# A change to a kernel

A Trainium2 kernel in raw Bass. Each change is traced through the code before it is run; then its result is given, and at the end why.

## The inputs

From the reference program:

~~~python
D_MODEL = 1024
BATCH = 1
SEQ = 512
DEPTH = 1
DEC_BATCH = 8
DEC_SEQ = 8
PAST_LEN = 4096
PAGE_SIZE = 128
CONV_CH = D_MODEL // 2
CONV_WIDTH = 31
N_HEADS = 8
HEAD_DIM = (D_MODEL // 2) // N_HEADS
ATT_W = N_HEADS * HEAD_DIM
N_IDX_HEADS = 8
IDX_DIM = 64
IDX_TOPK_MAX = 256
Q_BLOCK = 128
N_GROUPS = 4
EXPERTS_PER_GROUP = 8
N_EXPERTS = N_GROUPS * EXPERTS_PER_GROUP
TOP_K_IN_GROUP = 2
D_EXPERT = D_MODEL // 4
PLE_DIM = 256
LN_EPS = 1e-5
DEEPNORM_ALPHA = (2.0 * DEPTH) ** 0.25
DEEPNORM_BETA = (8.0 * DEPTH) ** -0.25
IDX_SCALE = (N_IDX_HEADS * IDX_DIM) ** -0.5
IN_SIZES = (CONV_CH, CONV_CH, ATT_W, ATT_W, ATT_W, N_IDX_HEADS * IDX_DIM, IDX_DIM, N_IDX_HEADS, D_MODEL, D_MODEL)
IN_COLS = sum(IN_SIZES)
IN_SPLITS = tuple(int(c) for c in np.cumsum(IN_SIZES)[:-1])
kernel_name = 'hybrid_conv_dsa_hmoe_deepnorm_step'
~~~

The reference program's inputs, by name, type and shape:

~~~text
x_prompt: float32 [1, 512, 1024]
x_sample: float32 [8, 8, 1024]
cache_k: float32 [1, 320, 128, 8, 64]
cache_v: float32 [1, 320, 128, 8, 64]
cache_kidx: float32 [1, 320, 128, 64]
state_conv: float32 [1, 8, 30, 512]
page_table: int32 [8, 32]
p_prompt: float32 [1, 1, 512, 256]
p_sample: float32 [1, 8, 8, 256]
ln0_g: float32 [1024]
ln0_b: float32 [1024]
w_in: float32 [1, 1024, 5192]
b_gate: float32 [1, 2048]
conv_w: float32 [1, 31, 512]
conv_b: float32 [1, 512]
lnc_g: float32 [1, 512]
lnc_b: float32 [1, 512]
w_conv_out: float32 [1, 512, 1024]
w_attn_out: float32 [1, 512, 1024]
w_o: float32 [1, 1024, 1024]
ln1_g: float32 [1, 1024]
ln1_b: float32 [1, 1024]
w_rg: float32 [1, 1024, 4]
b_rg: float32 [1, 4]
w_re: float32 [1, 1024, 32]
b_re: float32 [1, 32]
w_eg: float32 [1, 32, 1024, 256]
w_eu: float32 [1, 32, 1024, 256]
w_ed: float32 [1, 32, 256, 1024]
w_pg: float32 [1, 1024, 1024]
w_pp: float32 [1, 256, 1024]
ln2_g: float32 [1, 1024]
ln2_b: float32 [1, 1024]
~~~

## The kernel

This version passes the check below. Parts that the changes do not touch are left out, as marked.

~~~python
from contextlib import ExitStack
import numpy as np
import concourse.bass as bass
from concourse import mybir
F32 = mybir.dt.float32
I32 = mybir.dt.int32
U32 = mybir.dt.uint32
ALU = mybir.AluOpType
ACT = mybir.ActivationFunctionType
AX = mybir.AxisListType
P = 128
D = 1024
KC = D // P
NP = 512
NB, NQ = 8, 8
NS = NB * NQ
N = NP + NS
PT = NP // P
TILES = [(t * P, P) for t in range(PT)] + [(NP, NS)]
NT = len(TILES)
H, HD = 8, 64
CC = H * HD // P
CW = 31
PRE = CW - 1
PAGES, PG, NPOOL = 32, 128, 320
PAST = PAGES * PG
HALF = PAST // 2
WORK = HALF + NQ // 2
TOPS = 256
TOPP = 128
NG, EG, NE, F = 4, 8, 32, 256
FC = F // P
PLE = 256
EPS = 1e-5
GQ = 4
NGR = NS // GQ
KEYS = TOPS + NS
ALPHA = 2.0 ** 0.25
ISC = float((H * HD) ** -0.5)
ASC = float(HD ** -0.5)
NEG = -3.0e38
TAKEN = -3.3e38
CUT = -3.2e38
FAR = -1.0e30
C_A, C_B, C_Q, C_K, C_V, C_QI, C_KI, C_GC, C_GA = 0, 512, 1024, 1536, 2048, 2560, 3072, 3144, 4168
GW = 256
WSLOTS = 3
RING = 4
KXS = 4
KXP = 8
BLK = 64
NOVER = (2 * N - NE) // (BLK + 1)
NBLK = NE + NOVER
XR = 6
YR = 4
def block_order():
    order, e, o = [], 0, 0
    while e < NE or o < NOVER:
        for _ in range(2 if e < NE - 2 else 1):
            if e < NE:
                order.append(("base", e))
                e += 1
        if o < NOVER:
            order.append(("over", o))
            o += 1
    return order
BLOCKS = block_order()
POS = {b: p for p, b in enumerate(BLOCKS)}
def block_id(p):
    kind, n = BLOCKS[p]
    return n if kind == "base" else NE + n
# ... lines 72 to 96 left out
    at, col, parts = 0, {}, []
# ... lines 98 to 102 left out
CONST, CCOL = constants()
UNITS = PT * H
def schedule():
    jobs = []
# ... lines 107 to 113 left out
    jobs += [("scn",), ("scnew",)]
    jobs += [("kxT", 1, p, s) for p in range(KXP) for s in range(2)]
    jobs += [("sc", i, c, b) for c in range(4) for b in range(4) for i in range(2)]
    for g in range(2):
        jobs += [("qiP", g, c) for c in range(2)]
    jobs += [("kiP",)] + [("kw", t) for t in range(PT)]
    for kind in "kq":
        for g in range(2):
            for c in range(2):
                jobs += [(kind + "P", g, c), (kind + "S", g, c)]
    jobs += [("ktok", t) for t in range(NT)]
    for g in range(2):
        jobs += [("v", g, t) for t in range(NT)]
    jobs += [("state", s) for s in range(2)]
    for kind in "ba":
        for g in range(2):
            for c in range(2):
                jobs += [(kind + "P", g, c), (kind + "S", g, c)]
    for g in range(4):
        for c in range(2):
            jobs += [("gcP", g, c), ("gcS", g, c)]
    jobs += [("offs",)]
    jobs += [("pi", t, h) for t in range(1, PT) for h in range(H)]
    jobs += [("ncS",), ("ncP",)]
# ... lines 138 to 148 left out
    for kind in ("cb", "ab"):
# ... lines 150 to 162 left out
JOBS = schedule()
NUM = {j: n for n, j in enumerate(JOBS)}
def after(*job):
    return NUM[job] + 1
TKINDS = ("pi", "qk", "cbP", "cbS", "abP", "abS", "wo", "pg", "pp")
TNUM = {}
for _j in JOBS:
    if _j[0] in TKINDS:
        TNUM[_j] = len(TNUM)
TJOBS = list(TNUM)
TR = 4
TAKEN_AT = {}
for _j in TJOBS:
    if _j[0] != "qk":
        TAKEN_AT[_j] = len(TAKEN_AT) + 1
LN_ORDER = [PT] + list(range(PT))
WGROUPS = ([(C_QI + g * GW, GW, ("qiS", g), ("qiP", g, 1)) for g in range(2)]
           + [(C_KI, 72, ("kiS",), ("kw", PT - 1))]
           + [(C_K + g * GW, GW, ("kP", g, 0), ("kS", g, 1)) for g in range(2)]
           + [(C_Q + g * GW, GW, ("qP", g, 0), ("qS", g, 1)) for g in range(2)]
           + [(C_V + g * GW, GW, ("v", g, 0), ("v", g, NT - 1)) for g in range(2)]
           + [(C_B + g * GW, GW, ("bP", g, 0), ("bS", g, 1)) for g in range(2)]
           + [(C_A + g * GW, GW, ("aP", g, 0), ("aS", g, 1)) for g in range(2)]
           + [(C_GC + g * GW, GW, ("gcP", g, 0), ("gcS", g, 1)) for g in range(4)]
           + [(C_GA + g * GW, GW, ("gaP", g, 0), ("gaS", g, 1)) for g in range(4)]
           + [(g * GW, GW, ("cbP", g, 0), ("cbS", g, 1), "w_conv_out") for g in range(4)]
           + [(g * GW, GW, ("abP", g, 0), ("abS", g, 1), "w_attn_out") for g in range(4)]
           + [(g * GW, GW, ("wo", g, 0), ("wo", g, NT - 1), "w_o") for g in range(4)])
for _g in range(4):
    WGROUPS += [(_g * GW, GW, ("pg", _g, 0), ("pg", _g, NT - 1), "w_pg"), (_g * GW, GW, ("pp", _g, 0), ("pp", _g, NT - 1), "w_pp")]
GROUP_AT = {g[2]: n for n, g in enumerate(WGROUPS)}
ROOT_BEFORE = {("hT", PT, 0): 0, ("qiS", 0): 1, ("kxT", 0, 0, 0): 2, ("kxT", 0, 2, 0): 3, ("kxT", 0, 4, 0): 4}
INDEXER_GROUP = {"qiS": 0, "qiP": 0, "kiS": 2, "kiP": 2, "kw": 2}
def hold(eng, passed, signal, value):
    eng.wait_ge(signal, value)
    eng.sem_inc(passed, 1)
def program(nc, I, O, S):
    ctx = ExitStack()
    with ctx:
        KB = 256
        arena = ctx.enter_context(nc.sbuf_tensor("arena", [P, 207 * KB + 128], F32))
        top = [0]
        def view(at, shape):
            n = int(np.prod(shape))
            ap = arena[:, at:at + n]
            if len(shape) == 2:
                ap = ap.rearrange("p (a b) -> p a b", b=shape[1])
            elif len(shape) == 3:
                ap = ap.rearrange("p (a b c) -> p a b c", b=shape[1], c=shape[2])
            elif len(shape) == 4:
                ap = ap.rearrange("p (a b c d) -> p a b c d", b=shape[1], c=shape[2], d=shape[3])
            return ap
        def take(*shape):
            at = top[0]
            top[0] += (int(np.prod(shape)) + 7) // 8 * 8
            assert top[0] <= 207 * KB + 128, (shape, top[0] / KB)
            return view(at, shape)
        def sem(name):
            return ctx.enter_context(nc.semaphore(name))
        cst = take(CONST.shape[1])
        C = {k: cst[:, a:a + n] for k, (a, n) in CCOL.items()}
# ... lines 224 to 229 left out
        gate = take(NT, 2)
        ht_at = top[0]
        hT = take(KC, N)
        wring = take(WSLOTS, KC, GW)
        x_at = top[0]
        mixT = take(KC, N)
        gluP = take(CC, PRE + NP)
        gluS = take(CC, NB, PRE + NQ)
        convo = take(CC, N)
        ki_at = top[0]
        kiT = [take(4, PAGES, PG // 2), view(ki_at - 4 * PAGES * PG // 2, (4, PAGES, PG // 2))]
        assert ki_at - 4 * PAGES * PG // 2 >= x_at + 2 * P * HD // KXP
        q_at = top[0]
        qT = take(CC, N)
# ... lines 244 to 252 left out
        ktok = take(2, H * HD)
# ... lines 254 to 265 left out
        cvec = take(CC, 34)
# ... lines 267 to 273 left out
        gs = take(CC, NS)
        offs_at = top[0]
        offs = take(2, NS).bitcast(I32)
        bias = take(KEYS)
# ... lines 278 to 296 left out
        assert 4 * 2 * H * HD <= KC * N and x_at + KC * N + 4 * 2 * H * HD <= ki_at
        def kv(g, u):
            return kv_odd[u // 4][:, u % 4, :] if g % 2 else kv_even[:, u, :]
        qz = view(q_at + 2 * CC * N, (NS, CC, H))
        assert NS * CC * H <= PT * H * HD
        hres = view(ki_at, (NT, D))
        gaT = view(q_at, (KC, N))
        assert q_at + 2 * CC * N <= q_at + KC * N
        oT = view(q_at + 2 * CC * N + NT * H * HD, (CC, N))
        lng1 = view(q_at, (D,))
        lnb1 = view(q_at + D, (D,))
        ctok = view(x_at + KC * N, (2, 512))
        csig = view(x_at + KC * N + 1024, (CC, N))
        def region(at, end):
            at = [at]
            def get(*shape):
                a = at[0]
                at[0] += int(np.prod(shape))
                assert at[0] <= end, (shape, at[0], end)
                return view(a, shape)
            return get
# ... lines 318 to 324 left out
        def up_weights(e):
            return e[:, 0:2 * KC * F].rearrange("p (k h c) -> p k h c", k=KC, h=2)
        def down_weights(e):
            return e[:, 2 * KC * F:].rearrange("p (c d) -> p c d", c=FC)
# ... lines 329 to 367 left out
        PS = [ctx.enter_context(nc.psum_tensor(f"ps{i}", [P, 512], F32)) for i in range(8)]
        const_in = sem("const_in")
        vec_in = sem("vec_in")
# ... lines 371 to 377 left out
        full = sem("full")
        drained = sem("drained")
# ... lines 380 to 386 left out
        kt_out = [sem("kt_out0"), sem("kt_out1")]
        taken = sem("taken")
        glu_ready = sem("glu_ready")
# ... lines 390 to 392 left out
        qz_clear = sem("qz_clear")
        qz_ready = sem("qz_ready")
        vpad_ready = sem("vpad_ready")
        max_ready = sem("max_ready")
        exp_done = sem("exp_done")
        p_ready = sem("p_ready")
        conv_ready = sem("conv_ready")
        cnorm_ready = sem("cnorm_ready")
        csilu_ready = sem("csilu_ready")
        idx_ready = sem("idx_ready")
        kv_in = [sem(f"kv_in{i}") for i in range(2 * GQ)]
        ps_clear = sem("ps_clear")
        k_turned = sem("k_turned")
# ... lines 406 to 461 left out
        def _(sp):
# ... lines 463 to 467 left out
            def load_x(i):
                t = LN_ORDER[i]
                at, rows = TILES[t]
                src = I["x_prompt"][at:at + rows, :] if t < PT else I["x_sample"]
                sp.dma_start(xt[0:rows, i % 2, :], src).then_inc(x_in[i % 2], 16)
            def load_w(n):
                if n >= WSLOTS:
                    sp.wait_ge(full, after(*WGROUPS[n - WSLOTS][3]))
                at, cols = WGROUPS[n][:2]
                if len(WGROUPS[n]) == 4:
                    src = I["w_in"].rearrange("(p k) c -> p k c", k=KC)
                elif WGROUPS[n][4] == "w_pg":
                    src = I["w_pg"].rearrange("(p k) c -> p k c", k=KC)
                else:
                    src = I[WGROUPS[n][4]].rearrange("(k p) c -> p k c", p=P)
                sp.dma_start(wring[:, n % WSLOTS, 0:src.shape[1], 0:cols], src[:, :, at:at + cols]).then_inc(w_in_[n % WSLOTS], 16)
            def load_expert(e):
                s = e % 3
                sp.dma_start(eset[s][:, 0:2 * KC * F], I["w_gu"][e * P:(e + 1) * P, :]).then_inc(up_in[s], 16)
                sp.dma_start(eset[s][:, 2 * KC * F:], I["w_dn"][e * P:(e + 1) * P, :]).then_inc(down_in[s], 16)
# ... lines 488 to 491 left out
            for i, t in enumerate(LN_ORDER):
# ... lines 493 to 495 left out
                if i + 2 < NT:
                    load_x(i + 2)
            sp.dma_start(O["conv_s"][:, 0:PRE - NQ, :], I["state"].rearrange("(b r) c -> b r c", b=NB)[:, NQ:, :]).then_inc(stdone, 16)
            for n in range(WSLOTS, len(WGROUPS)):
                if WGROUPS[n][2] == ("abP", 0, 0):
# ... lines 501 to 529 left out
            def load_y(t):
                at, rows = TILES[t]
                sp.dma_start(ytok[0:rows, t % 3].rearrange("p j d -> p (j d)"),
                             S["ypair"].rearrange("(n j) d -> n (j d)", j=2)[at:at + rows, :]).then_inc(yt_in[t % 3], 16)
# ... lines 534 to 547 left out
            for t in range(2):
                sp.wait_ge(h_out[t], 16 * (3 - t))
            sp.wait_ge(kt_out[0], 48)
            sp.wait_ge(kt_out[1], 32)
        @block.gpsimd
        def _(pl):
            nc.gpsimd.memset(bias, 0.0).then_inc(vpad_ready, 1)
            pl.wait_ge(vpad_ready, 1)
            nc.gpsimd.memset(vtok[NS:P, PT, :], 0.0).then_inc(vpad_ready, 1)
            pl.wait_ge(vpad_ready, 2)
            pl.dma_start(pgi, I["pt_cols"]).then_inc(pages_in, 16)
            pl.wait_ge(pages_in, 16)
            for j in range(KXP):
                nc.gpsimd.tensor_scalar(kxi[:, :, j], pgi, KXP, j, ALU.mult, ALU.add).then_inc(kxi_ready, 1)
            pl.wait_ge(kxi_ready, KXP)
            src = I["cache_kidx"].rearrange("a (j r) d -> (a j) (r d)", j=KXP)
# ... lines 564 to 568 left out
                        pl.wait_ge(full, after("kxT", o // KXP, o % KXP, 1))
                    pl.indirect_dma_start(kx[m % KXS], None, src,
                                          bass.IndirectOffsetOnAxis(ap=kxi[:, i, j:j + 1], axis=0)
                                          ).then_inc(kx_in[m % KXS], 16)
            pl.wait_ge(full, after("sc", 1, 3, 3))
            nc.gpsimd.memset(gluP[:, :, 0:PRE], 0.0).then_inc(glu_ready, 1)
            pl.wait_ge(drained, after("offs"))
            def gather_keys(g):
                if g >= 2:
                    pl.wait_ge(pv_done, g - 1)
                for j in range(GQ):
                    for t in range(2):
                        n = g * GQ + j
                        pl.indirect_dma_start(kv(g, 2 * j + t), None, I["kv"],
                                              bass.IndirectOffsetOnAxis(ap=offs[:, t, n:n + 1], axis=0)
                                              ).then_inc(kv_in[g % 2 * GQ + j], 16)
            gather_keys(0)
            pl.wait_ge(full, after("pv", UNITS - 1))
            pl.wait_ge(st_out, 16 * 2 * NT)
            nc.gpsimd.memset(qz, 0.0).then_inc(qz_clear, 1)
            pl.wait_ge(drained, after("cbS", 3, 1))
            for g in range(1, NGR):
                gather_keys(g)
            pl.wait_ge(wr_in, 48)
            nc.gpsimd.memset(fill, 2 * N).then_inc(fill_set, 1)
            pl.wait_ge(fill_set, 1)
            pl.dma_start(S["pairs"].rearrange("(s i) o -> s (i o)", s=BLK), fill[0:BLK]).then_inc(filled, 16)
# ... lines 596 to 601 left out
            pl.wait_ge(full, after("pT", NT - 1))
            nc.gpsimd.memset(xg, 0.0).then_inc(xg_clear, 1)
            pl.wait_ge(xg_clear, 1)
            pl.wait_ge(scattered, 32 * NT)
# ... lines 606 to 608 left out
            def load_over(i):
                if i:
                    pl.wait_ge(y_full, POS[("over", i - 1)] + 1)
                else:
                    pl.wait_ge(full, after("pp", 3, NT - 1))
                ix = bass.IndirectOffsetOnAxis(ap=widx[:, i:i + 1], axis=0)
                pl.indirect_dma_start(oset[:, 0:2 * KC * F], None, I["w_gu"], ix,
                                      bounds_check=NE * P - 1, oob_is_err=False).then_inc(over_up_in, 16)
                pl.indirect_dma_start(oset[:, 2 * KC * F:], None, I["w_dn"], ix,
                                      bounds_check=NE * P - 1, oob_is_err=False).then_inc(over_down_in, 16)
            def gather(p):
                if p >= XR:
                    pl.wait_ge(xt_full, p - XR + 1)
                i = block_id(p)
                pl.indirect_dma_start(xg[:, p % XR, :], None, S["x1"].rearrange("n (h d) -> (n h) d", h=2),
                                      bass.IndirectOffsetOnAxis(ap=glist[:, i:i + 1], axis=0),
                                      bounds_check=2 * N - 1, oob_is_err=False).then_inc(xg_in[p % XR], 16)
            def scatter(p):
                i = block_id(p)
                pl.wait_ge(y_act, p + 1)
                pl.indirect_dma_start(S["ypair"].rearrange("n (h d) -> (n h) d", h=2),
                                      bass.IndirectOffsetOnAxis(ap=slist[:, i:i + 1], axis=0), ys[:, p % YR, :], None,
                                      bounds_check=4 * N - 1, oob_is_err=False).then_inc(y_out[p % YR], 16)
# ... lines 632 to 644 left out
        def _(pe):
            def bank(job):
                n = NUM[job]
                if n >= RING:
                    pe.wait_ge(drained, n - RING + 1)
                return PS[n % RING]
            def group(job):
                if job in GROUP_AT or job[0] in INDEXER_GROUP:
                    n = GROUP_AT[job] if job in GROUP_AT else INDEXER_GROUP[job[0]]
                    if job[0] in ("qiP", "qiS"):
                        n = job[1]
                    pe.wait_ge(w_in_[n % WSLOTS], 16 * (n // WSLOTS + 1))
                    group.slot = n % WSLOTS
            def weights(c0, c1):
                return wring[:, group.slot, :, c0:c1]
            def feature_rows(out, w, a, b):
                for k in range(KC):
                    mm = nc.tensor.matmul(out, w[:, k], hT[:, k, a:b], start=(k == 0), stop=(k == KC - 1))
                return mm
            def token_rows(out, w, t):
                at, rows = TILES[t]
                for k in range(KC):
                    mm = nc.tensor.matmul(out, hT[:, k, at:at + rows], w[:, k], start=(k == 0), stop=(k == KC - 1))
                return mm
            pairs = []
            def head_sums(c, b):
                pe.wait_ge(drained, after("sc", 1, c, b))
                for i in range(2):
                    nb = 4 * i + b
                    for e in range(2):
                        r = 64 * (e ^ i) + 32 * i
                        mm = nc.tensor.matmul(PS[4 + c][r:r + 32, :], w2[64 * e:64 * e + 64, nb, :],
                                              rel[64 * e:64 * e + 64, (4 * c + b) % 2, i, :], start=(b == 0), stop=(b == 3))
                mm.then_inc(summed, 1)
# ... lines 679 to 683 left out
                def turn_keys(g):
                    for j in range(GQ):
                        pe.wait_ge(kv_in[g % 2 * GQ + j], 32 * (g // 2 + 1))
                        for t in range(2):
                            m = 4 * g + j
                            if m >= 2:
                                pe.wait_ge((k_act, k_dve)[t], m - 1)
                            for c in range(CC):
                                mm = nc.tensor.transpose(PS[2 + (2 * m + t) % 4][:, c * P:(c + 1) * P],
                                                         kv(g, 2 * j + t)[:, c * P:(c + 1) * P], ident)
                            mm.then_inc(k_turned, 1)
# ... lines 695 to 708 left out
                def turn_rows(g):
                    pe.wait_ge(om_ready, g + 1)
                    first = NS - GQ - g * GQ
                    nc.tensor.matmul(PS[1][0:NS, :], C["qcol"][:, first:first + NS], om[:, g % 2, :],
                                     start=(g == 0), stop=(g == NGR - 1)).then_inc(ot_full, 1)
                def turn_weights(g):
                    pe.wait_ge(bexp_done, g + 1)
                    if g:
                        pe.wait_ge(bpt_ready, g)
                    for t in range(2):
                        nc.tensor.transpose(PS[7][:, t * P:(t + 1) * P], psm[:, t * P:(t + 1) * P], ident)
                    nc.tensor.transpose(PS[7][0:NS, 2 * P:3 * P], psm[:, 2 * P:KEYS], ident).then_inc(bpt_full, 1)
                def values(g):
                    pe.wait_ge(bpt_ready, g + 1)
                    if g:
                        pe.wait_ge(om_ready, g)
                    for t in range(3):
                        for j in range(GQ):
                            v = kv(g, 2 * j + t)[:, H * HD:] if t < 2 else vtok[:, PT, :]
                            mm = nc.tensor.matmul(PS[0][32 * j:32 * j + H, :], ptm[:, t, 32 * j:32 * j + H], v,
                                                  start=(t == 0), stop=(t == 2))
                    mm.then_inc(pv_done, 1)
# ... lines 731 to 742 left out
            for job in JOBS:
# ... lines 744 to 748 left out
                if kind == "vec":
                    pe.wait_ge(const_in, 64)
                    pe.wait_ge(vec_in, 32)
                    for c in range(CC):
                        mm = nc.tensor.transpose(ps[:, c * 34:c * 34 + 34], vec_rows[0:34, 0, c * P:(c + 1) * P], ident[0:34, 0:34])
# ... lines 754 to 766 left out
                elif kind == "ncS":
                    pe.wait_ge(glu_ready, 1 + 3 * CC)
                    for c in range(CC):
                        mm = nc.tensor.transpose(ps[0:NS, c * P:(c + 1) * P], gs[:, c, :], ident)
# ... lines 771 to 793 left out
                elif kind == "pv":
                    t, h = divmod(a[0], H)
                    o = 64 * (h % 2)
                    pe.wait_ge(drained, after("pt", a[0]))
                    for j in range(t + 1):
                        mm = nc.tensor.matmul(ps[o:o + 64, 0:P], vtok[:, j, h * 64:h * 64 + 64], ptile[:, a[0] % 2, j, :],
                                              start=(j == 0), stop=(j == t))
                elif kind == "cv":
                    at, rows = TILES[a[0]]
                    if a[0] == 0:
                        pe.wait_ge(conv_ready, 2 * CC)
                    for c in range(CC):
                        mm = nc.tensor.transpose(ps[0:rows, c * P:(c + 1) * P], convo[:, c, at:at + rows], ident)
                elif kind == "cn":
                    rows = TILES[a[0]][1]
                    pe.wait_ge(cnorm_ready, a[0] + 1)
                    for c in range(CC):
# ... lines 811 to 833 left out
                elif kind == "rt":
                    pe.wait_ge(wr_in, 48)
                    pe.wait_ge(drained, after("x1T", a[0], 1))
                    mm = token_rows(ps[0:TILES[a[0]][1], 0:NG + NE], wr, a[0])
                elif kind == "pg":
# ... lines 839 to 863 left out
                elif kind == "qiS":
                    pe.wait_ge(drained, after("hT", PT, 1))
                    for j in range(2):
                        mm = feature_rows(ps[:, j * NS:(j + 1) * NS], weights(j * P, j * P + P), NP, N)
# ... lines 868 to 886 left out
                elif kind == "sc":
                    i, c, b = a
                    if job == ("sc", 0, 0, 0):
                        pe.wait_ge(drained, after("kxT", 1, KXP - 1, 1))
                        pe.wait_ge(w2_ready, NB)
                    if i == 0:
# ... lines 893 to 928 left out
                elif kind == "state":
                    pe.wait_ge(vec_in, 64)
                    for c in range(CC):
                        mm = nc.tensor.transpose(ps[:, c * 120:c * 120 + 120], ktok[0:120, a[0], c * P:(c + 1) * P], ident[0:120, 0:120])
# ... lines 933 to 935 left out
            def turn(p):
                pe.wait_ge(xg_in[p % XR], 16 * (p // XR + 1))
                if p >= 2:
                    pe.wait_ge(xt_drained, p - 1)
                for j in range(4):
                    mm = nc.tensor.transpose(PS[p % 2][:, j * P:(j + 1) * P], xg[:, p % XR, j * P:(j + 1) * P], ident)
                mm.then_inc(xt_full, 1)
# ... lines 943 to 962 left out
            def hid_turn(p):
                pe.wait_ge(hid_ready, p + 1)
                if p >= 1:
                    pe.wait_ge(ht_drained, p)
                nc.tensor.transpose(PS[4][:, 0:P], hid[:, p % 2, :], ident).then_inc(ht_full, 1)
# ... lines 968 to 983 left out
            pe.wait_ge(prow_ready, 1)
            pe.wait_ge(drained, len(JOBS))
            nc.tensor.transpose(PS[4][:, 0:NBLK], prowf[0:NBLK], ident[0:NBLK, 0:NBLK]).then_inc(plist_full, 1)
            pe.wait_ge(glist_ready, 1)
# ... lines 988 to 1000 left out
        def _(act):
            act.dma_start(vec_rows[0:34, 0, :], I["cvec"]).then_inc(vec_in, 16)
            act.dma_start(vec_rows[0:16, 1, 0:P], I["b_gate"].rearrange("(r c) -> r c", c=P)).then_inc(vec_in, 16)
            cp = ACT.Copy
            def root(n, rows):
                act.wait_ge(var_ready, n + 1)
                nc.scalar.activation(mv[0:rows, 3:4], mv[0:rows, 2:3], ACT.Sqrt).then_inc(root_ready, 1)
            def hand_over(job, width, rows=P, func=cp, scale=1.0):
                i = TNUM[job]
                if i >= TR:
                    old = TJOBS[i - TR]
                    if old[0] == "qk":
                        act.wait_ge(full, after("pt", old[1]))
                    else:
                        act.wait_ge(taken, TAKEN_AT[old])
                return nc.scalar.activation(tbuf[0:rows, i % TR, 0:width], PS[NUM[job] % RING][0:rows, 0:width], func, scale=scale)
            def exponentials(u):
                t = u // H
                tb = tbuf[:, TNUM[("qk", u)] % TR, 0:(t + 1) * P]
                act.wait_ge(max_ready, u + 1)
                nc.scalar.activation(tb, tb, ACT.Exp, bias=um[:, u % 4, 0:1], accum_out=um[:, u % 4, 1:2]).then_inc(exp_done, 1)
            def sample_attention():
                act.wait_ge(nc_out, 16 * (NB + 1))
# ... lines 1024 to 1042 left out
            for job in JOBS:
# ... lines 1044 to 1113 left out
                elif kind == "ktok":
                    t = a[0]
                    rows = TILES[t][1]
                    if t >= 2:
                        act.wait_ge(kt_out[t % 2], 16 * (t // 2))
                    ins = nc.scalar.activation(ktok[0:rows, t % 2, :], ps[0:rows, :], cp)
                elif kind == "v":
# ... lines 1121 to 1127 left out
                    if a == (0, 0):
                        act.wait_ge(qz_ready, 1)
                    ins = nc.scalar.activation(gaT[:, 2 * a[0] + a[1], 0:NP], ps[:, :], ACT.Sigmoid, bias=bgate[:, 8 + 2 * a[0] + a[1]:9 + 2 * a[0] + a[1]])
                elif kind == "gaS":
                    ins = nc.scalar.activation(gaT[:, 2 * a[0] + a[1], NP:N], ps[:, 0:NS], ACT.Sigmoid, bias=bgate[:, 8 + 2 * a[0] + a[1]:9 + 2 * a[0] + a[1]])
                elif kind == "ncS":
                    ins = nc.scalar.activation(ktok[0:NS, 0, :], ps[0:NS, :], cp)
                elif kind == "ncP":
                    ins = nc.scalar.activation(ktok[0:PRE, 1, :], ps[0:PRE, :], cp)
                elif kind == "offs":
                    ins = nc.scalar.activation(offs, ps[:, 0:2 * NS].rearrange("p (t n) -> p t n", t=2), cp)
                elif kind == "pi":
                    ins = hand_over(job, (a[0] + 1) * P, func=ACT.Relu)
# ... lines 1141 to 1183 left out
                elif kind == "state":
                    ins = nc.scalar.activation(gluS[:, :, 4 * a[0]:4 * a[0] + 4, 0:PRE],
                                               ps[:, 0:480].rearrange("p (c b r) -> p c b r", c=CC, b=4), cp)
                ins.then_inc(drained, 1)
                if kind == "rt" and a[0] == NT - 1:
                    for n_ in range(2):
# ... lines 1190 to 1195 left out
                    exponentials(UNITS - 1)
                if kind == "ncP":
                    act.wait_ge(drained, n + 1)
                    act.dma_start(O["conv_p"], ktok[0:PRE, 1, :]).then_inc(nc_out, 16)
                    for b in range(NB):
                        act.dma_start(O["conv_s"][b, PRE - NQ:PRE, :], ktok[b * NQ:(b + 1) * NQ, 0, :]).then_inc(nc_out, 16)
                if kind == "kw":
                    act.wait_ge(drained, n + 1)
                    dst = O["kidx_p"][at:at + rows, :] if a[0] < PT else O["kidx_s"]
                    act.dma_start(dst, kw[0:rows, a[0], 0:64]).then_inc(st_out, 16)
                if kind == "ktok":
                    at = TILES[t][0]
                    act.wait_ge(drained, n + 1)
                    dst = O["k_p"][at:at + rows, :] if t < PT else O["k_s"]
                    act.dma_start(dst, ktok[0:rows, t % 2, :]).then_inc(kt_out[t % 2], 16)
                    if t == NT - 1:
                        for s in range(2):
                            act.wait_ge(kt_out[s], 16 * (3 - s))
                        for s in range(2):
                            act.dma_start(ktok[0:120, s, :], I["state"][120 * s:120 * s + 120, :]).then_inc(vec_in, 16)
                if kind == "v" and a[0] == 1:
                    at, rows = TILES[a[1]]
                    act.wait_ge(drained, n + 1)
                    dst = O["v_p"][at:at + rows, :] if a[1] < PT else O["v_s"]
                    act.dma_start(dst, vtok[0:rows, a[1], :]).then_inc(st_out, 16)
            def sigmoid_act(p):
                act.wait_ge(u_full, p + 1)
                if p:
                    act.wait_ge(a_done, p)
                nc.scalar.activation(sig, PS[2 + p % 2][:, 0:P], ACT.Sigmoid).then_inc(s_done, 1)
            def rows_act(p):
                act.wait_ge(y_full, p + 1)
                if p >= YR:
                    act.wait_ge(y_out[p % YR], 16 * (p // YR))
                nc.scalar.activation(ys[:, p % YR, :], PS[5 + p % 2][:, :], cp).then_inc(y_act, 1)
# ... lines 1231 to 1239 left out
        def _(dve):
            steps = [0]
            def step(ins):
                steps[0] += 1
                ins.then_inc(norm_step, 1)
                dve.wait_ge(norm_step, steps[0])
# ... lines 1246 to 1263 left out
            entry_norm(1)
            dve.wait_ge(drained, after("kw", PT))
            nc.vector.tensor_tensor(zsel[0:NS, :].rearrange("p (a h q) -> p a h q", a=2, h=H),
                                    C["qsel"][0:NS, :].rearrange("p (a h q) -> p a h q", a=2, h=H),
                                    kw[0:NS, NT - 1, 64:72].unsqueeze(1).unsqueeze(3).to_broadcast([NS, 2, H, NQ]),
                                    ALU.mult).then_inc(z_ready, 1)
            entry_norm(2)
            dve.wait_ge(drained, after("wcol"))
            for b in range(NB):
                nc.vector.tensor_scalar(w2[:, b, :], C["w2mask"][:, b * 32:(b + 1) * 32], wcol[:, b:b + 1], None,
                                        ALU.mult).then_inc(w2_ready, 1)
            entry_norm(3)
            entry_norm(4)
            dve.wait_ge(drained, after("scnew"))
            step(nc.vector.tensor_tensor(work[:, HALF:], scn, C["newmask"], ALU.add))
            for c in range(4):
# ... lines 1280 to 1286 left out
            L = [lst[:, i, :] for i in range(8)]
            V = nc.vector
# ... lines 1289 to 1323 left out
            step(V.tensor_tensor(own.rearrange("p (b q) -> p b q", b=NB), C["bsel"][0:NS].unsqueeze(2).to_broadcast([NS, NB, NQ]),
                                 sm[0:NS, 0:NQ].unsqueeze(1).to_broadcast([NS, NB, NQ]), ALU.mult))
            V.tensor_scalar(own, own, 1.0, -FAR, ALU.subtract, ALU.mult).then_inc(lists_ready, 1)
            def slot(job, width, rows=P):
                dve.wait_ge(drained, NUM[job] + 1)
                return tbuf[0:rows, TNUM[job] % TR, 0:width]
            for c in range(CC):
                dve.wait_ge(drained, after("aS", 1, 1))
                V.tensor_tensor(gluP[:, c, PRE:], gluP[:, c, PRE:], convo[:, c, 0:NP], ALU.mult).then_inc(glu_ready, 1)
                V.tensor_tensor(gs[:, c, :].rearrange("p (b q) -> p b q", b=NB), gluS[:, c, :, PRE:],
                                convo[:, c, NP:N].rearrange("p (b q) -> p b q", b=NB), ALU.mult).then_inc(glu_ready, 1)
                dve.wait_ge(glu_ready, 1 + 3 * c + 2)
                V.tensor_copy(gluS[:, c, :, PRE:], gs[:, c, :].rearrange("p (b q) -> p b q", b=NB)).then_inc(glu_ready, 1)
            for t in range(1, PT):
                w = (t + 1) * P
                if t > 1:
                    dve.wait_ge(bias_ready, t - 1)
                for h in range(H):
                    wi = kw[:, t, 64 + h:65 + h]
# ... lines 1343 to 1354 left out
            def weigh(u):
                w = (u // H + 1) * P
                tb = tbuf[:, TNUM[("qk", u)] % TR, 0:w]
                dve.wait_ge(exp_done, u + 1)
                step(V.reciprocal(um[:, u % 4, 2:3], um[:, u % 4, 1:2]))
                V.tensor_scalar(tb, tb, um[:, u % 4, 2:3], None, ALU.mult).then_inc(p_ready, 1)
# ... lines 1361 to 1371 left out
            dve.wait_ge(qz_clear, 1)
            V.tensor_copy(knew, kT[:, :, NP:N])
            for j in range(2):
                o = 64 * j
                ins = V.tensor_copy(qz[o:o + 64].rearrange("p n c h -> p n (c h)")[:, :, j::10], qT[o:o + 64, :, NP:N].rearrange("p c n -> p n c"))
            ins.then_inc(qz_ready, 1)
            for c in range(CC):
                for out, src in ((convo[:, c, 0:NP], lambda w: gluP[:, c, w:w + NP]),
                                 (convo[:, c, NP:N].rearrange("p (b q) -> p b q", b=NB), lambda w: gluS[:, c, :, w:w + NQ])):
                    step(V.tensor_scalar(out, src(0), cvec[:, c, 0:1], cvec[:, c, CW:CW + 1], ALU.mult, ALU.add))
                    for w in range(1, CW - 1):
                        step(V.scalar_tensor_tensor(out, src(w), cvec[:, c, w:w + 1], out, ALU.mult, ALU.add))
                    V.scalar_tensor_tensor(out, src(CW - 1), cvec[:, c, CW - 1:CW], out, ALU.mult, ALU.add).then_inc(conv_ready, 1)
            def moments(n, rows, parts):
                for i, x in enumerate(parts):
                    ins = V.bn_stats(st[0:rows, i, :], x)
                step(ins)
                step(V.bn_aggr(mv[0:rows, 0:2], st[0:rows, 0:len(parts)]))
                V.tensor_scalar(mv[0:rows, 2:3], mv[0:rows, 1:2], EPS, None, ALU.add).then_inc(var_ready, 1)
                dve.wait_ge(root_ready, n + 1)
                step(V.reciprocal(mv[0:rows, 2:3], mv[0:rows, 3:4]))
            for t in range(NT):
                rows = TILES[t][1]
                dve.wait_ge(drained, after("cv", t))
                x = ctok[0:rows, t % 2, :]
                moments(NT + t, rows, [x])
                V.tensor_scalar(x, x, mv[0:rows, 0:1], mv[0:rows, 2:3], ALU.subtract, ALU.mult).then_inc(cnorm_ready, 1)
            for t in range(NT):
                at, rows = TILES[t]
                dve.wait_ge(drained, after("cn", t))
                V.tensor_tensor(convo[:, :, at:at + rows], convo[:, :, at:at + rows], csig[:, :, at:at + rows], ALU.mult).then_inc(csilu_ready, 1)
            for g in range(4):
                for c in range(2):
                    for kind, at, n in (("cbP", 0, NP), ("cbS", NP, NS)):
                        m = mixT[:, 2 * g + c, at:at + n]
                        V.tensor_tensor(m, m, slot((kind, g, c), n), ALU.mult).then_inc(taken, 1)
            dve.wait_ge(drained, after("cbS", 3, 1))
            V.memset(PS[0][:, :], 0.0).then_inc(ps_clear, 1)
            V.memset(PS[6][:, :], 0.0).then_inc(ps_clear, 1)
# ... lines 1411 to 1459 left out
            dve.wait_ge(router_ready, 1)
            dve.wait_ge(drained, after("rt", NT - 1))
            gmax, gsum, grp, emax, esum, p1, p2, i1, i2, tmp_, pgt, both = rr
            io = C["iota"]
            def spread(v, n):
                return v.unsqueeze(2).to_broadcast([P, NT, n])
            def along(n):
                return io[:, 0:n].unsqueeze(1).to_broadcast([P, NT, n])
            def first(out, x, m, n, t1):
                step(V.tensor_tensor(t1, x, spread(m, n), ALU.is_equal))
                step(V.scalar_tensor_tensor(t1, t1, -float(n), along(n), ALU.mult, ALU.add))
                step(V.tensor_reduce(out, t1, AX.X, ALU.min))
                step(V.tensor_scalar(out, out, float(n), None, ALU.add))
# ... lines 1473 to 1510 left out
            def ple_gate(g):
                for t in range(NT):
                    rows = TILES[t][1]
                    V.tensor_copy(pgk[0:rows, t, :], slot(("pg", g, t), GW, rows)).then_inc(taken, 1)
            def ple_add(g):
                if g == 0:
                    dve.wait_ge(x1_out, 16 * NT)
                    dve.wait_ge(full, after("x1T", NT - 1, 1))
                for t in range(NT):
                    rows = TILES[t][1]
                    r = hres[0:rows, t, g * GW:(g + 1) * GW]
                    tb = slot(("pp", g, t), GW, rows)
                    dve.wait_ge(taken, TAKEN_AT[("pg", g, t)])
                    step(V.tensor_tensor(pgk[0:rows, t, :], pgk[0:rows, t, :], tb, ALU.mult))
                    V.scalar_tensor_tensor(r, r, ALPHA, pgk[0:rows, t, :], ALU.mult, ALU.add).then_inc(taken, 1)
                dve.wait_ge(taken, TAKEN_AT[("pp", g, NT - 1)])
# ... lines 1527 to 1567 left out
            def xt_dve(p):
                dve.wait_ge(xt_full, p + 1)
                if p >= 3:
                    dve.wait_ge(u_full, p - 2)
                V.tensor_copy(xT[:, p % 3].rearrange("p j r -> p (j r)"), PS[p % 2][:, :]).then_inc(xt_drained, 1)
            def hid_dve(p):
                dve.wait_ge(s_done, p + 1)
                V.tensor_tensor(act_, sig, PS[2 + p % 2][:, 0:P], ALU.mult).then_inc(a_done, 1)
                dve.wait_ge(a_done, p + 1)
                if p >= 2:
                    dve.wait_ge(ht_full, p - 1)
                V.tensor_tensor(hid[:, p % 2, :], act_, PS[2 + p % 2][:, P:2 * P], ALU.mult).then_inc(hid_ready, 1)
                dve.wait_ge(hid_ready, p + 1)
            def ht_dve(p):
                dve.wait_ge(ht_full, p + 1)
                if p >= 2:
                    dve.wait_ge(y_full, p - 1)
                V.tensor_copy(hidT[:, p % 2, :], PS[4][:, 0:P]).then_inc(ht_drained, 1)
# ... lines 1586 to 1604 left out
def kernel(**inputs):
# ... lines 1606 to 1610 left out
    arrays = {
# ... lines 1612 to 1615 left out
        "pt_rows": np.tile(np.repeat(pt, NQ, 0), (2, 1)), "pt_cols": pt.reshape(2, P).T,
# ... lines 1617 to 1631 left out
    I = {k: nc.dram_tensor("in_" + k, v.shape, mybir.dt.from_np(v.dtype), kind="ExternalInput").ap() for k, v in arrays.items()}
# ... lines 1633 to 1635 left out
    O = {k: nc.dram_tensor("out_" + k, s, F32, kind="ExternalOutput").ap() for k, s in outs.items()}
    S = {"x1": nc.dram_tensor("scr_x1", [N, D], F32, kind="Internal").ap(),
         "ypair": nc.dram_tensor("scr_ypair", [2 * N, D], F32, kind="Internal").ap(),
         "pairs": nc.dram_tensor("scr_pairs", [NBLK * BLK, 1], I32, kind="Internal").ap(),
         "h": nc.dram_tensor("scr_h", [N, D], F32, kind="Internal").ap()}
# ... lines 1641 to 1649 left out
~~~

## The check

Each version is built for the chip and then run in the instruction-level simulator with its race detector on. The run must end, and the outputs must be finite and agree with the reference within bounds. A version can fail by a data race, a semaphore race, a deadlock, NaN or inf, wrong values, a read of memory that it has not written, or a refusal by the build. The simulator fills memory that was never written with NaN and refuses most reads of bytes that still belong to an earlier tile.

## Change 1, to the kernel above

~~~diff
--- before.py
+++ after.py
@@ -117,6 +117,11 @@
     for g in range(2):
         jobs += [("qiP", g, c) for c in range(2)]
     jobs += [("kiP",)] + [("kw", t) for t in range(PT)]
+    jobs += [("state", s) for s in range(2)]
+    for g in range(2):
+        for kind in "ba":
+            for c in range(2):
+                jobs += [(kind + "P", g, c), (kind + "S", g, c)]
     for kind in "kq":
         for g in range(2):
             for c in range(2):
@@ -124,11 +129,6 @@
     jobs += [("ktok", t) for t in range(NT)]
     for g in range(2):
         jobs += [("v", g, t) for t in range(NT)]
-    jobs += [("state", s) for s in range(2)]
-    for kind in "ba":
-        for g in range(2):
-            for c in range(2):
-                jobs += [(kind + "P", g, c), (kind + "S", g, c)]
     for g in range(4):
         for c in range(2):
             jobs += [("gcP", g, c), ("gcS", g, c)]
@@ -178,11 +178,10 @@
 LN_ORDER = [PT] + list(range(PT))
 WGROUPS = ([(C_QI + g * GW, GW, ("qiS", g), ("qiP", g, 1)) for g in range(2)]
            + [(C_KI, 72, ("kiS",), ("kw", PT - 1))]
+           + [(at + g * GW, GW, (kind + "P", g, 0), (kind + "S", g, 1)) for g in range(2) for kind, at in (("b", C_B), ("a", C_A))]
            + [(C_K + g * GW, GW, ("kP", g, 0), ("kS", g, 1)) for g in range(2)]
            + [(C_Q + g * GW, GW, ("qP", g, 0), ("qS", g, 1)) for g in range(2)]
            + [(C_V + g * GW, GW, ("v", g, 0), ("v", g, NT - 1)) for g in range(2)]
-           + [(C_B + g * GW, GW, ("bP", g, 0), ("bS", g, 1)) for g in range(2)]
-           + [(C_A + g * GW, GW, ("aP", g, 0), ("aS", g, 1)) for g in range(2)]
            + [(C_GC + g * GW, GW, ("gcP", g, 0), ("gcS", g, 1)) for g in range(4)]
            + [(C_GA + g * GW, GW, ("gaP", g, 0), ("gaS", g, 1)) for g in range(4)]
            + [(g * GW, GW, ("cbP", g, 0), ("cbS", g, 1), "w_conv_out") for g in range(4)]
@@ -190,6 +189,13 @@
            + [(g * GW, GW, ("wo", g, 0), ("wo", g, NT - 1), "w_o") for g in range(4)])
 for _g in range(4):
     WGROUPS += [(_g * GW, GW, ("pg", _g, 0), ("pg", _g, NT - 1), "w_pg"), (_g * GW, GW, ("pp", _g, 0), ("pp", _g, NT - 1), "w_pp")]
+CLEN = PRE + NP + NB * (PRE + NQ) - PRE
+PRODUCTS = {}
+_n = 0
+for _j in JOBS[NUM[("bP", 1, 0)]:]:
+    _take = min(3, (2 if NUM[_j] < NUM[("aS", 1, 1)] else CC) * CW - _n)
+    PRODUCTS[_j] = range(_n, _n + _take)
+    _n += _take
 GROUP_AT = {g[2]: n for n, g in enumerate(WGROUPS)}
 ROOT_BEFORE = {("hT", PT, 0): 0, ("qiS", 0): 1, ("kxT", 0, 0, 0): 2, ("kxT", 0, 2, 0): 3, ("kxT", 0, 4, 0): 4}
 INDEXER_GROUP = {"qiS": 0, "qiP": 0, "kiS": 2, "kiP": 2, "kw": 2}
@@ -233,8 +239,9 @@
         wring = take(WSLOTS, KC, GW)
         x_at = top[0]
         mixT = take(KC, N)
-        gluP = take(CC, PRE + NP)
-        gluS = take(CC, NB, PRE + NQ)
+        glu = take(CC, PRE + NP + NB * (PRE + NQ))
+        gluP = glu[:, :, 0:PRE + NP]
+        gluS = glu[:, :, PRE + NP:].rearrange("p c (b r) -> p c b r", b=NB)
         convo = take(CC, N)
         ki_at = top[0]
         kiT = [take(4, PAGES, PG // 2), view(ki_at - 4 * PAGES * PG // 2, (4, PAGES, PG // 2))]
@@ -300,6 +307,8 @@
         qz = view(q_at + 2 * CC * N, (NS, CC, H))
         assert NS * CC * H <= PT * H * HD
         hres = view(ki_at, (NT, D))
+        acc = view(ki_at, (2, CLEN + PRE))
+        prod = view(ki_at + 2 * (CLEN + PRE), (3, CLEN + PRE))
         gaT = view(q_at, (KC, N))
         assert q_at + 2 * CC * N <= q_at + KC * N
         oT = view(q_at + 2 * CC * N + NT * H * HD, (CC, N))
@@ -396,6 +405,8 @@
         max_ready = sem("max_ready")
         exp_done = sem("exp_done")
         p_ready = sem("p_ready")
+        prod_ready = sem("prod_ready")
+        conv_add = sem("conv_add")
         conv_ready = sem("conv_ready")
         cnorm_ready = sem("cnorm_ready")
         csilu_ready = sem("csilu_ready")
@@ -572,6 +583,37 @@
                                           ).then_inc(kx_in[m % KXS], 16)
             pl.wait_ge(full, after("sc", 1, 3, 3))
             nc.gpsimd.memset(gluP[:, :, 0:PRE], 0.0).then_inc(glu_ready, 1)
+            pl.wait_ge(glu_ready, 1)
+            def gated(c):
+                pl.wait_ge(drained, after("aS", c // 2, c % 2))
+                sig_s = convo[:, c, NP:N].rearrange("p (b q) -> p b q", b=NB)
+                nc.gpsimd.tensor_tensor(gs[:, c, :].rearrange("p (b q) -> p b q", b=NB), gluS[:, c, :, PRE:], sig_s,
+                                        ALU.mult).then_inc(glu_ready, 1)
+                nc.gpsimd.tensor_tensor(gluP[:, c, PRE:], gluP[:, c, PRE:], convo[:, c, 0:NP], ALU.mult).then_inc(glu_ready, 1)
+                pl.wait_ge(glu_ready, 1 + 3 * c + 2)
+                nc.gpsimd.tensor_copy(gluS[:, c, :, PRE:], gs[:, c, :].rearrange("p (b q) -> p b q", b=NB)).then_inc(glu_ready, 1)
+            def conv(c):
+                a = acc[:, c % 2]
+                for w in range(1, CW):
+                    k = c * (CW - 1) + w - 1
+                    p = prod[:, k % 3]
+                    pl.wait_ge(prod_ready, c * CW + w + 1)
+                    if w > 1:
+                        pl.wait_ge(conv_add, k)
+                    if w < CW - 1:
+                        nc.gpsimd.tensor_tensor(a[:, 0:CLEN], a[:, 0:CLEN], p[:, 0:CLEN], ALU.add).then_inc(conv_add, 1)
+                    else:
+                        sample = [v[:, PRE + NP:].rearrange("p (b r) -> p b r", b=NB)[:, :, 0:NQ] for v in (a, p)]
+                        nc.gpsimd.tensor_tensor(convo[:, c, NP:N].rearrange("p (b q) -> p b q", b=NB), sample[0], sample[1],
+                                                ALU.add).then_inc(conv_ready, 1)
+                        nc.gpsimd.tensor_tensor(convo[:, c, 0:NP], a[:, 0:NP], p[:, 0:NP], ALU.add).then_inc(conv_add, 1)
+            for c in range(0, CC, 2):
+                gated(c)
+                gated(c + 1)
+                conv(c)
+                conv(c + 1)
+            pl.wait_ge(conv_ready, CC)
+            pl.wait_ge(conv_add, CC * (CW - 1))
             pl.wait_ge(drained, after("offs"))
             def gather_keys(g):
                 if g >= 2:
@@ -801,7 +843,8 @@
                 elif kind == "cv":
                     at, rows = TILES[a[0]]
                     if a[0] == 0:
-                        pe.wait_ge(conv_ready, 2 * CC)
+                        pe.wait_ge(conv_ready, CC)
+                        pe.wait_ge(conv_add, CC * (CW - 1))
                     for c in range(CC):
                         mm = nc.tensor.transpose(ps[0:rows, c * P:(c + 1) * P], convo[:, c, at:at + rows], ident)
                 elif kind == "cn":
@@ -1014,6 +1057,23 @@
                     else:
                         act.wait_ge(taken, TAKEN_AT[old])
                 return nc.scalar.activation(tbuf[0:rows, i % TR, 0:width], PS[NUM[job] % RING][0:rows, 0:width], func, scale=scale)
+            def conv_product(m):
+                c, w = divmod(m, CW)
+                tap = cvec[:, c, w:w + 1]
+                if w == 0:
+                    act.wait_ge(glu_ready, 1 + 3 * c + 3)
+                    if c >= 2:
+                        act.wait_ge(conv_ready, c - 1)
+                        act.wait_ge(conv_add, (c - 1) * (CW - 1))
+                    out, bias_ = acc[:, c % 2, 0:CLEN], cvec[:, c, CW:CW + 1]
+                    nc.scalar.activation(out, glu[:, c, 0:CLEN], ACT.Identity, scale=tap, bias=bias_).then_inc(prod_ready, 1)
+                else:
+                    k = c * (CW - 1) + w - 1
+                    if k >= 3:
+                        act.wait_ge(conv_add, k - 2)
+                    if c and w <= 3:
+                        act.wait_ge(conv_ready, c)
+                    nc.scalar.activation(prod[:, k % 3, 0:CLEN], glu[:, c, w:w + CLEN], cp, scale=tap).then_inc(prod_ready, 1)
             def exponentials(u):
                 t = u // H
                 tb = tbuf[:, TNUM[("qk", u)] % TR, 0:(t + 1) * P]
@@ -1131,6 +1191,8 @@
                 elif kind == "gaS":
                     ins = nc.scalar.activation(gaT[:, 2 * a[0] + a[1], NP:N], ps[:, 0:NS], ACT.Sigmoid, bias=bgate[:, 8 + 2 * a[0] + a[1]:9 + 2 * a[0] + a[1]])
                 elif kind == "ncS":
+                    for i in range(2):
+                        act.wait_ge(kt_out[i], 16 * (3 - i))
                     ins = nc.scalar.activation(ktok[0:NS, 0, :], ps[0:NS, :], cp)
                 elif kind == "ncP":
                     ins = nc.scalar.activation(ktok[0:PRE, 1, :], ps[0:PRE, :], cp)
@@ -1199,6 +1261,11 @@
                     act.dma_start(O["conv_p"], ktok[0:PRE, 1, :]).then_inc(nc_out, 16)
                     for b in range(NB):
                         act.dma_start(O["conv_s"][b, PRE - NQ:PRE, :], ktok[b * NQ:(b + 1) * NQ, 0, :]).then_inc(nc_out, 16)
+                if kind == "vec":
+                    for s in range(2):
+                        act.dma_start(ktok[0:120, s, :], I["state"][120 * s:120 * s + 120, :]).then_inc(vec_in, 16)
+                for m in PRODUCTS.get(job, ()):
+                    conv_product(m)
                 if kind == "kw":
                     act.wait_ge(drained, n + 1)
                     dst = O["kidx_p"][at:at + rows, :] if a[0] < PT else O["kidx_s"]
@@ -1208,11 +1275,6 @@
                     act.wait_ge(drained, n + 1)
                     dst = O["k_p"][at:at + rows, :] if t < PT else O["k_s"]
                     act.dma_start(dst, ktok[0:rows, t % 2, :]).then_inc(kt_out[t % 2], 16)
-                    if t == NT - 1:
-                        for s in range(2):
-                            act.wait_ge(kt_out[s], 16 * (3 - s))
-                        for s in range(2):
-                            act.dma_start(ktok[0:120, s, :], I["state"][120 * s:120 * s + 120, :]).then_inc(vec_in, 16)
                 if kind == "v" and a[0] == 1:
                     at, rows = TILES[a[1]]
                     act.wait_ge(drained, n + 1)
@@ -1327,13 +1389,6 @@
             def slot(job, width, rows=P):
                 dve.wait_ge(drained, NUM[job] + 1)
                 return tbuf[0:rows, TNUM[job] % TR, 0:width]
-            for c in range(CC):
-                dve.wait_ge(drained, after("aS", 1, 1))
-                V.tensor_tensor(gluP[:, c, PRE:], gluP[:, c, PRE:], convo[:, c, 0:NP], ALU.mult).then_inc(glu_ready, 1)
-                V.tensor_tensor(gs[:, c, :].rearrange("p (b q) -> p b q", b=NB), gluS[:, c, :, PRE:],
-                                convo[:, c, NP:N].rearrange("p (b q) -> p b q", b=NB), ALU.mult).then_inc(glu_ready, 1)
-                dve.wait_ge(glu_ready, 1 + 3 * c + 2)
-                V.tensor_copy(gluS[:, c, :, PRE:], gs[:, c, :].rearrange("p (b q) -> p b q", b=NB)).then_inc(glu_ready, 1)
             for t in range(1, PT):
                 w = (t + 1) * P
                 if t > 1:
@@ -1375,13 +1430,6 @@
                 o = 64 * j
                 ins = V.tensor_copy(qz[o:o + 64].rearrange("p n c h -> p n (c h)")[:, :, j::10], qT[o:o + 64, :, NP:N].rearrange("p c n -> p n c"))
             ins.then_inc(qz_ready, 1)
-            for c in range(CC):
-                for out, src in ((convo[:, c, 0:NP], lambda w: gluP[:, c, w:w + NP]),
-                                 (convo[:, c, NP:N].rearrange("p (b q) -> p b q", b=NB), lambda w: gluS[:, c, :, w:w + NQ])):
-                    step(V.tensor_scalar(out, src(0), cvec[:, c, 0:1], cvec[:, c, CW:CW + 1], ALU.mult, ALU.add))
-                    for w in range(1, CW - 1):
-                        step(V.scalar_tensor_tensor(out, src(w), cvec[:, c, w:w + 1], out, ALU.mult, ALU.add))
-                    V.scalar_tensor_tensor(out, src(CW - 1), cvec[:, c, CW - 1:CW], out, ALU.mult, ALU.add).then_inc(conv_ready, 1)
             def moments(n, rows, parts):
                 for i, x in enumerate(parts):
                     ins = V.bn_stats(st[0:rows, i, :], x)
~~~

### Trace

1. Hunks in order, no judgement.
- `schedule`: `state` and the b/a jobs move from behind `v` to behind `kw`. The removed lines nest `kind` outside `g`, as the printed kernel does. The added lines give b0, a0, b1, a1.
- `WGROUPS`: the b/a groups move to n=3..6.
- `CLEN`, `PRODUCTS`: three products per job from `("bP", 1, 0)` on.
- `glu`: one buffer, with `gluP` and `gluS` as views.
- `acc`, `prod`: views at `ki_at`.
- Semaphores `prod_ready`, `conv_add`.
- GpSimd: `gated`, `conv`, and waits before `offs`.
- PE `cv`: new waits.
- ScalarE: `conv_product`, `kt_out` waits in `ncS`, the state load after `vec`, and the product loop. The old state load goes.
- VectorE: the gating and convolution blocks go.

2. Do weights and jobs agree? Groups: 0,1 qi; 2 ki; 3 b0; 4 a0; 5 b1; 6 a1; 7,8 k; 9,10 q; 11,12 v. Jobs run in that order. `load_w(3)` waits for `("qiP",0,1)`, `load_w(5)` for `("kw",PT-1)`, and `load_w(7)` for the last a0 job. `group` takes n from `GROUP_AT`, so slot and count follow: b0 slot 0, count 32; a1 slot 0, count 48. The order matches whichever nesting the old text had.

3. Layout of `glu`. Old sizes: 4*542=2168 and 4*304=1216, in all 3384, each a multiple of 8. New: 4*846=3384. `convo` and `ki_at` do not move. `gluS` takes columns 542..845 as 8 rows of 38, so the state write `gluS[:, :, 4*a[0]:..., 0:PRE]` keeps its shape.

4. Convolution index. `CLEN`=30+512+304-30=816. Tap w reads `glu[:, c, w:w+816]`, and the last reads 30..845, inside 846. Prompt output o sums glu[o+w]. Sample b, query q sits at 542+38b+q, at most 542+266+7=815. The `sample` views read `[:, :, 0:NQ]` from 542, thus never beyond 815, and 816..845 of `acc` and `prod` stay unread. Bias is added once, with tap 0. The values match the removed block up to rounding order.

5. Is every column of `glu` written before product 0? Columns 0..29: GpSimd memset, then `pl.wait_ge(glu_ready, 1)`. Columns 30..541: ScalarE's aP output, gated by GpSimd. `gluS` history comes from `state`, which now precedes b/a. `gluS` new columns come from the gated copy. GpSimd starts after `drained` at aS, and ScalarE waits `1+3c+3`: 4, 7, 10, 13. The copy itself waits `1+3c+2`, so its read of `gs` and overwrite of `gluS` are ordered.

6. Could `gated(1)` raise `glu_ready` to 4 before the copy of c=0 ends? Both are GpSimd instructions. The Trainium skill (GPSIMD) says each core serves its own partitions, in FIFO order per Q7, and an instruction completes once all eight are done. Every core therefore ends the copy first. All GpSimd operands here keep their partitions, so its cross-core warning does not apply.

7. Product count. Jobs bP..aS of g=1 are eight, 24 products by aS(1,1); the limit of 62 before it is not reached. Then three per job: 124 products end on the 42nd job. After the 8 come 16 (k,q), 5 (ktok), 10 (v), giving 39, so the last is in gc, before `offs`, `ncS` and `cv`.

8. Ring of three `prod` slots. k=0,1,2 need nothing. k=3 waits `conv_add` 1, which is the add of k=0, same slot. k=29 waits 27. The last tap of c=0 (k=29) is read by two adds, one raising `conv_ready`, one `conv_add`. Its slot is next written at k=32, w=3, which waits `conv_add` 30 and, by `w <= 3`, `conv_ready` 1. At k=119 the wait is 117. All closed.

9. `acc`. ScalarE writes c=0, c=1 freely. c=2 waits `conv_ready` 1 and `conv_add` 30, so both final adds of c=0 are over. GpSimd's in-place chain waits `conv_add` k for w>1: w=2 waits 1, w=30 of c=3 waits 119. The first add waits `prod_ready` c*31+2, which includes tap 0.

10. A cycle between ScalarE and GpSimd? Product 62 (c=2) waits `glu_ready` 10; GpSimd reaches `gated(2)` after `conv(1)`, needing products up to 61, already issued. `gated(2)` needs aS(1,0), drained long before. Product 31 needs `gated(1)`, which precedes `conv(0)`. PE waits directly on neither `glu_ready` nor `conv_ready`/`conv_add` until `ncS` (`glu_ready` 13) and `cv`; before that it waits on ScalarE's `drained`. `gated(3)` precedes `conv(2)`, so 13 is reached. GpSimd waits for `offs` after conv, and all products precede it. No cycle.

11. Aliases at `ki_at`. `acc` plus `prod` use 5*846=4230 floats of the 8192 of `kiT[0]`. PE's score reads end before b jobs, and ScalarE has waited for bP(1,0)'s `full`. Key gathers start only after `pl.wait_ge(conv_add, CC * (CW - 1))` and `conv_ready` CC. `hres` sits there too, much later. Whether some VectorE selection scratch lies there is in the left-out allocations; nothing printed puts it there.

12. `kiT[1]` covers glu and `convo`. The state and b/a writes now come sooner, but still behind the `sc` jobs on PE, and the memset already waits only for `sc`. `ctok` and `csig` take 3328 of glu's 3384 floats at `cv`, after all 120 adds. `convo` channels 0,1 are final-written by GpSimd while ScalarE writes sigmoid channels 2,3: disjoint.

13. `ktok`. State loads issue after ScalarE's `vec` work, so PE has already passed `vec_in` 32; `state` waits 64. Four loads give exactly 64. The ktok jobs overwrite these rows only after PE's state transposes by in-order `full`. `ncS` now carries the removed waits: `kt_out` 48 and 32, matching t=0,2,4 and t=1,3. `ncP` follows it. Whether an early alias of `ktok` exists is left out.

14. Removed VectorE code. Its `drained` wait guarded only gating; later code uses `slot` or own waits, and `step` counts dynamically. PE's `conv_ready` wait falls from 8 to CC=4, with `conv_add` 120 beside it. Later VectorE `convo` writes follow `cn`.

15. Operand legality. GpSimd touches only SBUF. ScalarE's scale and bias are `[P,1]` operands, allowed by the Trainium skill (ScalarE). Bias goes through Identity, only scale through Copy. `cvec` was written by the `vec` work, and the wait on `glu_ready` follows a GpSimd wait on later `drained` counts.

16. Weighing. No fault followed from the printed lines. The riskiest new access is ScalarE's overwrite of the `prod` slot read twice by the last tap; the waits of step 8, `conv_add` 30 and `conv_ready` 1, close it. What stays open is unseen aliasing at `ki_at` or of `ktok`. The forecast is a pass.

Verdict before the run: it passes the check (chance of passing: 76 in 100).

### Result

The version passed the check. It also gave the right result on a Trainium2 chip.

## Why change 1 passed

A near version failed with a data race:

~~~text
RaceCondition: Single-core race (core 0)
WRITE(arena) without proper synchronization with prior op READ(arena) that updates kt_out0 to 48, but this WRITE only waited on kt_out0 >= 32. The prior op is SDMA packets on HWDGE queue of Activation (qActDynamicHW) engines 0,1,2,3,4,5,6,7,8,9,10,11,12,13,14,15 (#13 on engine 0).
Prior Instruction I-7947 : ACT DMACopy wait:S[drained]>=130 out=[dt.float32@out_k_s_set:[[512, 64], [1, 512]]] in=[dt.float32@arena_set+40776:[[53120, 64], [1, 512]]] queue=qActDynamicHW mode=Copy oob_is_err=True cce_op=AluOpType.bypass single_packet=False ant_dge_precooked=False  update:S[kt_out0]+=16
[cut]
~~~

From that version to this one:

~~~diff
--- before.py
+++ after.py
@@ -1192,4 +1192,6 @@
                     ins = nc.scalar.activation(gaT[:, 2 * a[0] + a[1], NP:N], ps[:, 0:NS], ACT.Sigmoid, bias=bgate[:, 8 + 2 * a[0] + a[1]:9 + 2 * a[0] + a[1]])
                 elif kind == "ncS":
+                    for i in range(2):
+                        act.wait_ge(kt_out[i], 16 * (3 - i))
                     ins = nc.scalar.activation(ktok[0:NS, 0, :], ps[0:NS, :], cp)
                 elif kind == "ncP":
~~~

The easiest thing to lose was the guard on `ktok`. The old code, at `t == NT - 1`, waited `act.wait_ge(kt_out[s], 16 * (3 - s))` before it reloaded `ktok` with the state. Those same waits also protected the later `ncS` and `ncP` writes. The change moves the state load behind `vec` and deletes that block. After that, ScalarE's own last wait on slot 0 is the one for t=4, `16 * (t // 2)` = 32. It covers the stores of t=0 and t=2, but not the `k_s` store of t=4, which raises `kt_out0` to 48.

The near version lacked any further wait. Its message names that store, I-7947, reading `arena` over 64 rows of 512 into `out_k_s`, and a write that "only waited on kt_out0 >= 32". The writer is cut off; it is likely `ncS` writing `ktok[0:NS, 0, :]`.

The rule comes from the message and the DMA page of the Trainium skill: of a DMA's completion count only the full value shows that the transfer has finished, and later compute on the issuing engine does not. The two lines added under `ncS` wait for 48 and 32, which are three stores of slot 0 and two of slot 1. `ncP` follows on the same engine and is covered too. The near version on a chip: not run.

The trace in hindsight. The forecast was right. Step 13 decided it: it found that `ncS` carries the removed waits and matched 48 to t=0,2,4 and 32 to t=1,3. One clause of step 12 is false in its timing, without effect on the verdict: the final adds into `convo` channels 0 and 1 do not run while ScalarE writes the sigmoids of channels 2 and 3. The first of them waits `prod_ready` 31, and product 30 is issued only in the 11th job from `("bP", 1, 0)`, after `aS(1,1)`. Step 16 names the `prod` slot as the riskiest access, and step 8 closes it correctly: k=32 waits `conv_add` 30 and `conv_ready` 1. The near version's fault lay in `ktok` instead, which the trace had already closed. Steps 11 and 13 left open aliases at `ki_at` and of `ktok`, whose allocations are partly left out. The simulator pass shows no race or wrong value from them in its run, and the chip run gave the right result.

To carry over. When a reload of a staging buffer is moved or deleted, list the DMA completion waits deleted with it, and check that the next writer of each slot still waits for the count of the last store that reads that slot.
